# LoRA kernel: first load moved to a hand-kept semaphore and the two critical sections merged into one

A Trainium2 kernel in Tile, reviewed for correctness before it was run.

## The reference

~~~python
import numpy as np
def setup_inputs():
    batch, seq, d_model, r = 16, 512, 768, 16
    return {
        "x": np.random.randn(batch, seq, d_model).astype(np.float32),
        "A": np.random.randn(d_model, r).astype(np.float32) * 0.1,
        "B": np.random.randn(r, d_model).astype(np.float32) * 0.1,
        "scale": 0.5,
    }
def reference(x: np.ndarray, A: np.ndarray, B: np.ndarray, scale: float) -> np.ndarray:
    lora = np.matmul(np.matmul(x, A), B)
    return (x + scale * lora).astype(np.float32)
import numpy as _np_drawn
_drawn = setup_inputs
def setup_inputs():
    _np_drawn.random.seed(5108608)
    return _drawn()
~~~

## The kernel before

This version passed the check below.

~~~python
from contextlib import ExitStack
import concourse.bass as bass
import concourse.tile as tile
from concourse import bass_utils, mybir
from concourse.bass import ds, ts
from concourse._compat import with_exitstack
MM_DT = mybir.dt.float16
PARTS = [8, 8, 16, 16, 16]
GROUP = 8
SUB = 4
APART = 4
SETS, SET = 3, 4
@with_exitstack
def tile_lora_fused_kernel(
    ctx: ExitStack,
    tc: tile.TileContext,
    x: bass.AP,
    A: bass.AP,
    B: bass.AP,
    scale: bass.AP,
    out: bass.AP,
):
    nc = tc.nc
    fp32 = mybir.dt.float32
    P = 128
    Q = 32
    NQ = P // Q
    x2 = x.flatten_outer_dims()
    out2 = out.flatten_outer_dims()
    T, D = x2.shape
    R = A.shape[1]
    NC = D // 64
    NG = sum(PARTS) // GROUP
    PAIRS = GROUP // 2
    assert sum(PARTS) * P == T and NG * GROUP == sum(PARTS)
    sc = float(scale)
    def sb(name, shape, dtype):
        return nc.alloc_sbuf_tensor(name, shape, dtype).ap()
    def ps(name, shape):
        return nc.alloc_psum_tensor(name, shape, fp32).ap()
    ROOM = sum(PARTS[:-1])
    x_all = sb("x_sb", [P, ROOM, D], fp32)
    a_rows = sb("a_rows", [P, 64 * R], fp32)
    a_t = sb("a_t", [P, 2, R, Q], fp32)
    w_one = sb("w_one", [Q, NC, 2, R], MM_DT)
    b_rows = sb("b_rows", [P, D], fp32)
    b_half = sb("b_half", [P, D], MM_DT)
    pick = sb("pick", [P, NQ, Q], MM_DT)
    w_bd = sb("w_bd", [P, NC, 2, P], MM_DT)
    b_mm = sb("b_mm", [P, D], MM_DT)
    xn = sb("xn", [P, GROUP, D], MM_DT)
    xt = sb("xt", [P, GROUP, D], MM_DT)
    y_bd = sb("y_bd", [P, GROUP, P], MM_DT)
    lora = [ps(f"lora_ps{i}", [P, 2, D]) for i in range(2)]
    y_ps = ps("ps_yt", [P, GROUP, Q])
    sems = []
    def sem(name):
        sems.append(nc.alloc_semaphore(name))
        return sems[-1]
    parts = []
    where = []
    tok = 0
    for i, S in enumerate(PARTS):
        parts.append(tok)
        where += [(i, s) for s in range(S)]
        tok += S * P
    def memory(t2, i, s, n):
        S = PARTS[i]
        return t2[ds(parts[i], S * P), :].rearrange("(p s) d -> p s d", s=S)[:, ds(s, n), :]
    def held(i, s, n):
        return tiles(where.index((i, s)), n)
    def tiles(t, n):
        return x_all[:, ds(t % ROOM, n), :]
    LOADS = [
        (0, 0, 2), (0, 2, 6), (1, 0, 8), (2, 0, 8), (2, 8, 8), (3, 0, 16), (4, 0, 8), (4, 8, 8)
    ]
    s_load = [sem(f"s_load{k}") for k in range(len(LOADS))]
    def load_of(t):
        i, s = where[t]
        return next(k for k, ld in enumerate(LOADS) if ld[0] == i and ld[1] <= s < ld[1] + ld[2])
    assert SETS * SET == NC
    s_a, s_b = sem("s_a"), sem("s_b")
    s_ready, s_brows, s_pick = sem("s_ready"), sem("s_brows"), sem("s_pick")
    s_w, s_bh, s_bp, s_bm = sem("s_w"), sem("s_bh"), sem("s_bp"), sem("s_bm")
    s_first, s_narrow, s_turned, s_taken = sem("s_first"), sem("s_narrow"), sem("s_turned"), sem("s_taken")
    s_y, s_spread, s_lora = sem("s_y"), sem("s_spread"), sem("s_lora")
    s_free = [sem(f"s_free{p}") for p in range(PAIRS)]
    s_out0, s_out1, s_raise = sem("s_out0"), sem("s_out1"), sem("s_raise")
    s_sum, s_out = tc.alloc_semaphore("s_sum"), tc.alloc_semaphore("s_out")
    MMS = 2 * NC
    STORES = [(0, 0, 8), (1, 0, 8), (2, 0, 16), (3, 0, 16), (4, 0, 16)]
    STORED = [where.index((i, s + n - 1)) // GROUP for i, s, n in STORES]
    def load(k):
        ld = LOADS[k]
        return nc.sync.dma_start(out=held(*ld), in_=memory(x2, *ld))
    load(0)
    def section_of_pool():
        return tc.tile_critical(sync_engine=mybir.EngineType.Pool, no_gpsimd_drain=True)
    def sync_first(e):
        load(1).then_inc(s_load[1], 16)
        e.wait_ge(s_ready, 1)
        blocks = A.rearrange("(c e) r -> c (e r)", e=64)
        for c in range(SETS):
            e.dma_start(
                out=a_rows[c : SET * SET : SET, :], in_=blocks[ds(c * SET, SET), :]
            ).then_inc(s_a, 16)
        e.wait_ge(s_brows, 1)
        e.dma_start(out=b_rows[0 : R * APART : APART, :], in_=B).then_inc(s_b, 16)
        for k in range(2, len(LOADS) - 2):
            load(k).then_inc(s_load[k], 16)
    def on_sync(e):
        def summed(k):
            e.wait_ge(s_sum, k + 1)
            if STORED[k] + 1 < NG:
                e.sem_inc(s_free[PAIRS - 1], 1)
        def store(k, done):
            st = STORES[k]
            e.dma_start(out=memory(out2, *st), in_=held(*st)).then_inc(done, 16)
        for p in range(2, PAIRS):
            e.sem_inc(s_free[p], 1)
        summed(0)
        summed(1)
        e.wait_ge(s_lora, 2 * PAIRS + 2)
        store(0, s_out0)
        store(1, s_out1)
        e.wait_ge(s_out0, 16)
        load(len(LOADS) - 2).then_inc(s_load[-2], 16)
        e.wait_ge(s_out1, 16)
        load(len(LOADS) - 1).then_inc(s_load[-1], 16)
        for k in range(2, len(STORES)):
            summed(k)
            if k == 2:
                e.wait_ge(s_raise, 6)
            if k + 1 < len(STORES):
                store(k, s_out)
    here = set()
    def narrowed(e, copy, g, first, n=SUB):
        t = g * GROUP + first
        for k in dict.fromkeys(load_of(t + k) for k in range(n)):
            if k and (e, k) not in here:
                here.add((e, k))
                e.wait_ge(s_load[k], 16)
        if g:
            e.wait_ge(s_taken, g)
        ins = copy(out=xn[:, ds(first, n), :], in_=tiles(t, n))
        ins.then_inc(s_narrow if g else s_first if first else s_a, 1)
    def gpsimd_first(e):
        e.memset(a_rows[0:Q], 0.0).then_inc(s_ready, 1)
        e.memset(b_rows, 0.0).then_inc(s_brows, 1)
        e.memset(pick, 0.0).then_inc(s_pick, 1)
        e.memset(w_bd.rearrange("p c k m -> p (c k m)").bitcast(fp32), 0.0)
        e.memset(y_bd.rearrange("p s m -> p (s m)").bitcast(fp32), 0.0).then_inc(s_ready, 1)
        e.wait_ge(s_pick, 1)
        e.affine_select(
            out=pick, in_=pick, compare_op=mybir.AluOpType.not_equal, fill=1.0, base=0,
            pattern=[[0, NQ], [-APART, Q]], channel_multiplier=1,
        ).then_inc(s_pick, 1)
    def on_gpsimd(e):
        narrowed(e, e.tensor_copy, 0, 0, SUB // 2)
        e.wait_ge(s_pick, 2)
        e.wait_ge(s_b, 16)
        e.tensor_copy(out=b_half, in_=b_rows).then_inc(s_bh, 1)
        e.wait_ge(s_ready, 3)
        e.tensor_copy(
            out=w_one.rearrange("i (c e) k r -> i c e (k r)", c=SETS),
            in_=a_t[0:Q].rearrange("i k r (e c) -> i c e (k r)", c=SET)[:, 0:SETS, 0:SET, :],
        ).then_inc(s_w, 1)
        e.wait_ge(s_w, 1)
        for b in range(NQ):
            e.tensor_copy(
                out=w_bd[ds(b * Q, Q), :, :, ds(b * Q, R)], in_=w_one
            ).then_inc(s_w, 1)
            e.wait_ge(s_w, b + 2)
        for g in range(1, NG):
            narrowed(e, e.tensor_copy, g, SUB)
    def on_scalar(e):
        narrowed(e, e.copy, 0, SUB // 2, SUB // 2)
        narrowed(e, e.copy, 0, SUB)
        e.wait_ge(s_bp, 1)
        e.copy(out=b_mm, in_=lora[0][:, 0, :]).then_inc(s_bm, 1)
        for g in range(NG):
            if g + 1 < NG:
                narrowed(e, e.copy, g + 1, 0)
            e.wait_ge(s_y, g + 1)
            for b in range(NQ):
                q = ds(b * Q, Q)
                last = e.mul(out=y_bd[q, :, q], in_=y_ps[q, :, :], mul=sc)
                if b == 0 and g + 1 < NG:
                    last.then_inc(s_narrow, 1)
            last.then_inc(s_spread, 1)
    def on_vector(e):
        e.wait_ge(s_a, SETS * 16 + 1)
        e.transpose(
            out=a_t[0:Q].rearrange("i k r c -> i (k r) c"),
            in_=a_rows[0:Q].rearrange("c (i k r) -> c (k r) i", k=2, r=R),
        ).then_inc(s_ready, 1)
        def turned(first, n):
            ts = [v[:, ds(first, n), :].bitcast(fp32) for v in (xt, xn)]
            return e.transpose(out=ts[0], in_=ts[1])
        def summed(g, p):
            xs = tiles(g * GROUP + 2 * p, 2)
            e.wait_ge(s_lora, g * PAIRS + p + 1)
            ins = e.tensor_tensor(out=xs, in0=xs, in1=lora[p % 2], op=mybir.AluOpType.add)
            if p + 1 == PAIRS and g in STORED:
                ins.then_inc(s_sum, 1)
            elif g + 1 < NG or p + 2 < PAIRS:
                ins.then_inc(s_free[p], 1)
        for h in range(2):
            e.wait_ge(s_first, h + 1)
            ins = turned(h * SUB, SUB)
        ins.then_inc(s_turned, 1)
        for g in range(NG):
            if g + 1 < NG:
                e.wait_ge(s_narrow, 3 * (g + 1))
                turned(0, GROUP).then_inc(s_turned, 1)
            for p in range(PAIRS):
                summed(g, p)
    def on_tensor(e):
        xv = xt.rearrange("p s (c j k) -> p s c j k", c=NC, k=2)
        def projected(first, last):
            for m in range(first, last):
                c, k = divmod(m, 2)
                mm = e.matmul(
                    y_ps, w_bd[:, c, k, :], xv[:, :, c, :, k],
                    start=(m == 0), stop=(m == MMS - 1),
                )
                if m == 0:
                    mm.then_inc(s_turned, -1)
                if m == 1:
                    mm.then_inc(s_taken, 1)
                if m == MMS - 1:
                    mm.then_inc(s_y, 1)
        def raised(p):
            if p == 0:
                e.wait_ge(s_spread, 1)
            free = s_free[(p + 2) % PAIRS]
            e.wait_ge(free, 1)
            t = lora[p % 2]
            mms = []
            for k in range(2):
                for n0, w in ((0, 512), (512, 256)) if k == 0 else ((0, 256), (256, 512)):
                    mms.append(e.matmul(
                        t[:, k, ds(n0, w)], y_bd[:, 2 * p + k, :], b_mm[:, ds(n0, w)],
                        start=True, stop=True,
                    ))
            if p == 0:
                mms[0].then_inc(s_raise, 1)
                mms[2].then_inc(s_spread, -1)
            mms[1].then_inc(free, -1)
            mms[-1].then_inc(s_lora, 1)
        e.wait_ge(s_pick, 2)
        e.wait_ge(s_bh, 1)
        for n0, w in ((0, 512), (512, 256)):
            last = e.matmul(
                lora[0][:, 0, ds(n0, w)], pick.rearrange("p b r -> p (b r)"),
                b_half[:, ds(n0, w)], start=True, stop=True,
            )
        last.then_inc(s_bp, 1)
        e.wait_ge(s_w, 1 + NQ)
        e.wait_ge(s_turned, 1)
        projected(0, MMS)
        e.wait_ge(s_bm, 1)
        with e.Fori(0, NG - 1):
            raised(0)
            raised(1)
            e.wait_ge(s_turned, 1)
            projected(0, MMS // 2)
            raised(2)
            raised(3)
            projected(MMS // 2, MMS)
        for p in range(PAIRS):
            raised(p)
    with section_of_pool():
        sync_first(nc.sync)
        gpsimd_first(nc.gpsimd)
    section = ExitStack()
    section.enter_context(section_of_pool())
    on_sync(nc.sync)
    on_gpsimd(nc.gpsimd)
    on_scalar(nc.scalar)
    on_vector(nc.vector)
    on_tensor(nc.tensor)
    nums = [s.num for s in sems]
    assert nums == list(range(nums[0], nums[0] + len(nums)))
    nc.gpsimd.wait_ge(s_sum, len(STORED))
    nc.gpsimd.sem_clear(range(nums[0], nums[-1] + 1))
    section.close()
    with tc.tile_critical(sync_engine=mybir.EngineType.PE, no_gpsimd_drain=True) as so_far:
        nc.tensor.wait_ge(s_out, (len(STORES) - 3) * 16)
    last = nc.sync.dma_start(out=memory(out2, *STORES[-1]), in_=held(*STORES[-1]))
    tc.add_manual_dep(
        last.ins, so_far.name,
        mybir.DependencyInfo(mybir.DependencyClass.NoSync, mybir.DependencyReason.SCHED_ONLY),
    )
_INS = ['x', 'A', 'B', 'scale']
_OUTS = [((16, 512, 768), 'float32')]
_NUMBERS = {'scale': 0.5}
def kernel(**inputs):
    import numpy as _np
    import concourse.bacc as _bacc
    import concourse.tile as _tile
    from concourse import mybir as _mybir
    from concourse.bass_utils import run_bass_kernel_spmd as _run
    nc = _bacc.Bacc("TRN2", target_bir_lowering=False, num_devices=1)
    arrays, args = {}, []
    for name in _INS:
        if name in _NUMBERS:
            args.append(_NUMBERS[name])
            continue
        a = _np.ascontiguousarray(inputs[name])
        if a.dtype.kind in "iu":
            a = a.astype(_np.int64)
        arrays[f"in_{name}_dram"] = a
        args.append(nc.dram_tensor(f"in_{name}_dram", a.shape, _mybir.dt.from_np(a.dtype), kind="ExternalInput").ap())
    for i, (shape, dtype) in enumerate(_OUTS):
        dt = _mybir.dt.from_np(_np.dtype(dtype))
        args.append(nc.dram_tensor(f"out_{i}_dram", shape, dt, kind="ExternalOutput").ap())
    with _tile.TileContext(nc) as tc:
        tile_lora_fused_kernel(tc, *args)
    r = _run(nc, [arrays], core_ids=[0])
    got = tuple(r.results[0][f"out_{i}_dram"] for i in range(len(_OUTS)))
    return got[0]
~~~

## The change

The first load of `x` is taken out of Tile's own bookkeeping and reports on `s_load[0]`, so that only the engine that needs tiles 0 and 1 waits for it. A no-dependency group and a Pool `nop` declared as its fence let the section start before the load has landed. The setup section for Sync and Pool is then folded into the main section, which removes one section boundary. All loads now go through one `load(k)` that attaches its own increment.

~~~diff
--- before.py
+++ after.py
@@ -91,14 +91,25 @@
     STORES = [(0, 0, 8), (1, 0, 8), (2, 0, 16), (3, 0, 16), (4, 0, 16)]
     STORED = [where.index((i, s + n - 1)) // GROUP for i, s, n in STORES]
     def load(k):
         ld = LOADS[k]
-        return nc.sync.dma_start(out=held(*ld), in_=memory(x2, *ld))
-    load(0)
-    def section_of_pool():
-        return tc.tile_critical(sync_engine=mybir.EngineType.Pool, no_gpsimd_drain=True)
-    def sync_first(e):
-        load(1).then_inc(s_load[1], 16)
+        return nc.sync.dma_start(out=held(*ld), in_=memory(x2, *ld)).then_inc(s_load[k], 16)
+    first = load(0)
+    tc.no_tile_sem_insts.add(first.ins.name)
+    tc.add_to_no_dep_group("first", first.ins)
+    begun = nc.gpsimd.nop()
+    tc.declare_fence(begun.ins, group="first")
+    section = ExitStack()
+    section.enter_context(tc.tile_critical(sync_engine=mybir.EngineType.Pool, no_gpsimd_drain=True))
+    def on_sync(e):
+        def summed(k):
+            e.wait_ge(s_sum, k + 1)
+            if STORED[k] + 1 < NG:
+                e.sem_inc(s_free[PAIRS - 1], 1)
+        def store(k, done):
+            st = STORES[k]
+            e.dma_start(out=memory(out2, *st), in_=held(*st)).then_inc(done, 16)
+        load(1)
         e.wait_ge(s_ready, 1)
         blocks = A.rearrange("(c e) r -> c (e r)", e=64)
         for c in range(SETS):
             e.dma_start(
@@ -106,28 +117,20 @@
             ).then_inc(s_a, 16)
         e.wait_ge(s_brows, 1)
         e.dma_start(out=b_rows[0 : R * APART : APART, :], in_=B).then_inc(s_b, 16)
         for k in range(2, len(LOADS) - 2):
-            load(k).then_inc(s_load[k], 16)
-    def on_sync(e):
-        def summed(k):
-            e.wait_ge(s_sum, k + 1)
-            if STORED[k] + 1 < NG:
-                e.sem_inc(s_free[PAIRS - 1], 1)
-        def store(k, done):
-            st = STORES[k]
-            e.dma_start(out=memory(out2, *st), in_=held(*st)).then_inc(done, 16)
+            load(k)
         for p in range(2, PAIRS):
             e.sem_inc(s_free[p], 1)
         summed(0)
         summed(1)
         e.wait_ge(s_lora, 2 * PAIRS + 2)
         store(0, s_out0)
         store(1, s_out1)
         e.wait_ge(s_out0, 16)
-        load(len(LOADS) - 2).then_inc(s_load[-2], 16)
+        load(len(LOADS) - 2)
         e.wait_ge(s_out1, 16)
-        load(len(LOADS) - 1).then_inc(s_load[-1], 16)
+        load(len(LOADS) - 1)
         for k in range(2, len(STORES)):
             summed(k)
             if k == 2:
                 e.wait_ge(s_raise, 6)
@@ -136,16 +139,16 @@
     here = set()
     def narrowed(e, copy, g, first, n=SUB):
         t = g * GROUP + first
         for k in dict.fromkeys(load_of(t + k) for k in range(n)):
-            if k and (e, k) not in here:
+            if (e, k) not in here:
                 here.add((e, k))
                 e.wait_ge(s_load[k], 16)
         if g:
             e.wait_ge(s_taken, g)
         ins = copy(out=xn[:, ds(first, n), :], in_=tiles(t, n))
         ins.then_inc(s_narrow if g else s_first if first else s_a, 1)
-    def gpsimd_first(e):
+    def on_gpsimd(e):
         e.memset(a_rows[0:Q], 0.0).then_inc(s_ready, 1)
         e.memset(b_rows, 0.0).then_inc(s_brows, 1)
         e.memset(pick, 0.0).then_inc(s_pick, 1)
         e.memset(w_bd.rearrange("p c k m -> p (c k m)").bitcast(fp32), 0.0)
@@ -154,9 +157,8 @@
         e.affine_select(
             out=pick, in_=pick, compare_op=mybir.AluOpType.not_equal, fill=1.0, base=0,
             pattern=[[0, NQ], [-APART, Q]], channel_multiplier=1,
         ).then_inc(s_pick, 1)
-    def on_gpsimd(e):
         narrowed(e, e.tensor_copy, 0, 0, SUB // 2)
         e.wait_ge(s_pick, 2)
         e.wait_ge(s_b, 16)
         e.tensor_copy(out=b_half, in_=b_rows).then_inc(s_bh, 1)
@@ -269,13 +271,8 @@
             raised(3)
             projected(MMS // 2, MMS)
         for p in range(PAIRS):
             raised(p)
-    with section_of_pool():
-        sync_first(nc.sync)
-        gpsimd_first(nc.gpsimd)
-    section = ExitStack()
-    section.enter_context(section_of_pool())
     on_sync(nc.sync)
     on_gpsimd(nc.gpsimd)
     on_scalar(nc.scalar)
     on_vector(nc.vector)
~~~

## The check

The check is the build for the chip, then a run in the instruction-level simulator with its race detector on. The run must end, and the outputs must be finite and agree with the reference within bounds. The ways it can end:

A. it passes
B. a data race: two accesses to the same memory (SBUF, PSUM or DRAM) that nothing orders
C. a semaphore race: a wait that different increments can meet, or an increment or clear that is not ordered with a wait and can change what the wait sees
D. deadlock or hang: instructions wait on each other for ever, whether the build finds the cycle, the simulator stops, or the run times out
E. NaN or inf turns up in an output or on the way
F. wrong values: finite, but they differ from the reference by more than the check allows
G. a read of memory that was never written or still holds another tile's data, or an access out of bounds
H. the build refuses the kernel: no space, an operand or instruction that the hardware rules do not allow, or a check of the builder such as low-precision accumulation
I. the chip stops the program with an error

## The review, before the run

**The first load.** `load(0)` writes `x_all[0:2]`. The old version skipped the wait (`if k and (e, k) not in here`) because Tile made the section wait. Now `load` ends in `.then_inc(s_load[k], 16)` and the test is `if (e, k) not in here`.
- Only Pool reads tiles 0 and 1 early, in `narrowed(e, e.tensor_copy, 0, 0, SUB // 2)`. `load_of(0)` and `load_of(1)` are both 0, so it waits for `s_load[0]` at 16.
- Scalar's two group-0 pieces cover tiles 2-3 and 4-7, all load 1, and wait for `s_load[1]`.
- Vector overwrites tiles 0-1 in `summed(0, 0)`. It has already passed `e.wait_ge(s_a, SETS * 16 + 1)`. The 49 is three DMAs of 16 plus Pool's copy, so all four must have landed, and Pool's copy follows the load.
- `load(6)` reuses slots 0-7 only after `s_out0`.

**What the removed boundary ordered.** Each setup product needs another path.
- `a_rows`: memset, `s_ready` 1, Sync DMAs, `s_a` 49, Vector's transpose.
- `b_rows`: memset, `s_brows`, DMA, `s_b` 16, Pool's `b_half` copy, `s_bh`, TensorE.
- `pick`: memset, `s_pick` 1, `affine_select`, `s_pick` 2. TensorE waits for 2.
- `w_bd`: its memset carries no increment. The `y_bd` memset behind it on Pool does, and Pool waits for `s_ready` 3 before the block copies. The Trainium skill's GPSIMD page says each core takes instructions in its own order and completion needs all eight cores. Completion of the later memset therefore covers the earlier one.
- `y_bd`: the same wait for 3, then `s_w` 5 to TensorE, then `s_y` to Scalar's first write.

**Semaphore counts.**
- `s_ready` totals 3: two memsets and Vector's transpose. Vector's increment cannot meet Sync's wait for 1, because it needs `s_a` 49. That needs the DMAs Sync issues after the wait.
- `s_first` is 1 then 2, both from Scalar.
- `s_w` is 1 + 4.
- `s_free[2]` and `s_free[3]` still receive one credit each from Sync, now after loads 2-5 are issued. `raised(0)` and `raised(1)` take them. Vector's own increments on those semaphores come only after the credit is spent.
- `s_load[0]` was already in `sems`, so the numbers stay contiguous. It gets 16 once and is waited for once on Pool, the engine that later runs `sem_clear`.
- The clear still follows `s_sum` 5. Sync's wait for `s_raise` precedes its later `s_free[3]` credit, which the last groups need.

**Deadlock.** Sync waits only for Pool memsets before the loads of `A` and `B` and loads 2 to 5. Pool waits for `s_load[0]`, issued before the section, then `s_b`, then `s_ready` 3. Pool's `s_a` increment precedes that last wait in program order, so Vector is not held in a cycle.

**Python and scope.** The name `first` is shadowed only by parameters. `section` is entered before the functions are defined, but every call falls inside it. `first.ins` needs `then_inc` to return the instruction; chaining makes that likely, though no earlier line used its result.

**Numerics and layout.** No operand, dtype, PSUM bank or matmul flag changed.

**Least trusted place.** This is `tc.no_tile_sem_insts.add(first.ins.name)`, `tc.add_to_no_dep_group("first", first.ins)` and `tc.declare_fence(begun.ins, group="first")`. If Tile still made the section, the fence or the final store depend on `first` itself, it would wait for a count that is never raised, or refuse the build. The three calls fit together, though. The load raises no Tile semaphore, and later users of `x_all` depend on the fence instead. The fence is a bare `nop` that waits for nothing, so the real order rests on `s_load[0]`, checked above. `first` is also ready from the start and traced ahead of the section, so Sync should issue it first.

Chances: A 0.72, B 0.05, C 0.05, D 0.07, E 0.01, F 0.01, G 0.02, H 0.06, I 0.01.

Forecast: A

## The result

The version passed the check. It also gave the right result on a Trainium2 chip.

## An earlier try

An earlier version of this change deadlocked:

~~~text
DeadlockException: Deadlock detected!
simulate(): machine quiescent with 20 timeline(s) still parked — deadlock:
  core 0 I-112: parked on SemWait { wait: SyncWait { sync_type: semaphore, id: 102, ant_name: Some("s_load2"), wait_mode: sem_ge_imm, wait_value: Some(16), wait_reg: None }, receive_overhead_ns: 8 }
  core 0 I-132: parked on SemWait { wait: SyncWait { sync_type: semaphore, id: 101, ant_name: Some("s_load1"), wait_mode: sem_ge_imm, wait_value: Some(16), wait_reg: None }, receive_overhead_ns: 8 }
  core 0 I-133: parked on DeviceAcquire { device: Engine { engine: Activation, component: WAIT_STAGE }, role: OTHER, parts: DeviceParts { mask: 65535, mode: 0 } }
  core 0 I-135: parked on DeviceAcquire { device: Engine { engine: Activation, component: WAIT_STAGE }, role: OTHER, parts: DeviceParts { mask: 65535, mode: 0 } }
  core 0 I-137: parked on DeviceAcquire { device: Engine { engine: Activation, component: WAIT_STAGE }, role: OTHER, parts: DeviceParts { mask: 65535, mode: 0 } }
  core 0 I-199: parked on SemWait { wait: SyncWait { sync_type: semaphore, id: 117, ant_name: Some("s_first"), wait_mode: sem_ge_imm, wait_value: Some(1), wait_reg: None }, receive_overhead_ns: 7 }
[cut]
~~~

From that version to this one:

~~~diff
--- before.py
+++ after.py
@@ -92,12 +92,23 @@
     STORED = [where.index((i, s + n - 1)) // GROUP for i, s, n in STORES]
     def load(k):
         ld = LOADS[k]
-        return nc.sync.dma_start(out=held(*ld), in_=memory(x2, *ld))
-    load(0)
-    def section_of_pool():
-        return tc.tile_critical(sync_engine=mybir.EngineType.Pool, no_gpsimd_drain=True)
-    def sync_first(e):
-        pass
+        return nc.sync.dma_start(out=held(*ld), in_=memory(x2, *ld)).then_inc(s_load[k], 16)
+    first = load(0)
+    tc.no_tile_sem_insts.add(first.ins.name)
+    tc.add_to_no_dep_group("first", first.ins)
+    begun = nc.gpsimd.nop()
+    tc.declare_fence(begun.ins, group="first")
+    section = ExitStack()
+    section.enter_context(tc.tile_critical(sync_engine=mybir.EngineType.Pool, no_gpsimd_drain=True))
+    def on_sync(e):
+        def summed(k):
+            e.wait_ge(s_sum, k + 1)
+            if STORED[k] + 1 < NG:
+                e.sem_inc(s_free[PAIRS - 1], 1)
+        def store(k, done):
+            st = STORES[k]
+            e.dma_start(out=memory(out2, *st), in_=held(*st)).then_inc(done, 16)
+        load(1)
         e.wait_ge(s_ready, 1)
         blocks = A.rearrange("(c e) r -> c (e r)", e=64)
         for c in range(SETS):
@@ -107,15 +118,7 @@
         e.wait_ge(s_brows, 1)
         e.dma_start(out=b_rows[0 : R * APART : APART, :], in_=B).then_inc(s_b, 16)
         for k in range(2, len(LOADS) - 2):
-            pass
-    def on_sync(e):
-        def summed(k):
-            e.wait_ge(s_sum, k + 1)
-            if STORED[k] + 1 < NG:
-                e.sem_inc(s_free[PAIRS - 1], 1)
-        def store(k, done):
-            st = STORES[k]
-            e.dma_start(out=memory(out2, *st), in_=held(*st)).then_inc(done, 16)
+            load(k)
         for p in range(2, PAIRS):
             e.sem_inc(s_free[p], 1)
         summed(0)
@@ -124,9 +127,9 @@
         store(0, s_out0)
         store(1, s_out1)
         e.wait_ge(s_out0, 16)
-        load(len(LOADS) - 2).then_inc(s_load[-2], 16)
+        load(len(LOADS) - 2)
         e.wait_ge(s_out1, 16)
-        load(len(LOADS) - 1).then_inc(s_load[-1], 16)
+        load(len(LOADS) - 1)
         for k in range(2, len(STORES)):
             summed(k)
             if k == 2:
@@ -137,14 +140,14 @@
     def narrowed(e, copy, g, first, n=SUB):
         t = g * GROUP + first
         for k in dict.fromkeys(load_of(t + k) for k in range(n)):
-            if k and (e, k) not in here:
+            if (e, k) not in here:
                 here.add((e, k))
                 e.wait_ge(s_load[k], 16)
         if g:
             e.wait_ge(s_taken, g)
         ins = copy(out=xn[:, ds(first, n), :], in_=tiles(t, n))
         ins.then_inc(s_narrow if g else s_first if first else s_a, 1)
-    def gpsimd_first(e):
+    def on_gpsimd(e):
         e.memset(a_rows[0:Q], 0.0).then_inc(s_ready, 1)
         e.memset(b_rows, 0.0).then_inc(s_brows, 1)
         e.memset(pick, 0.0).then_inc(s_pick, 1)
@@ -155,7 +158,6 @@
             out=pick, in_=pick, compare_op=mybir.AluOpType.not_equal, fill=1.0, base=0,
             pattern=[[0, NQ], [-APART, Q]], channel_multiplier=1,
         ).then_inc(s_pick, 1)
-    def on_gpsimd(e):
         narrowed(e, e.tensor_copy, 0, 0, SUB // 2)
         e.wait_ge(s_pick, 2)
         e.wait_ge(s_b, 16)
@@ -270,11 +272,6 @@
             projected(MMS // 2, MMS)
         for p in range(PAIRS):
             raised(p)
-    with section_of_pool():
-        sync_first(nc.sync)
-        gpsimd_first(nc.gpsimd)
-    section = ExitStack()
-    section.enter_context(section_of_pool())
     on_sync(nc.sync)
     on_gpsimd(nc.gpsimd)
     on_scalar(nc.scalar)
~~~

## Which parts matter

Each of these was run through the same check:

- the change without its part at lines 110 to 118 (from `load(k).then_inc(s_load[k], 16)`) of the kernel before: deadlocked ("DeadlockException: Deadlock detected! / simulate(): machine quiescent with 30 timeline(s) still parked — deadlock: /   core 0 I-101: parked on DeviceAcquire { device: Engine { engine: Pool, component: WAIT_STAGE }, role: OTHER, parts: DeviceParts { mask: 65535, mode: 0 } }")
- the change without its part at lines 127 to 129 (from `load(len(LOADS) - 2).then_inc(s_load[-2], 16)`) of the kernel before: was refused by the build ("AssertionError: I-80: 2 semaphore updates (s_load6, s_load6) on one instruction; bass accepts 1. s_load6 would not mean that the data has landed. Put s_load6 on a later instruction that waits for s_load6. /   line 316, in kernel: tile_lora_fused_kernel(tc, *args) /   line 275, in tile_lora_fused_kernel: on_sync(nc.sync)")

## Why

The check passed with its race detector on. Both surroundings of the change, the hand-kept first load and the merged section, therefore hold in that run.

**The first load.** `load(0)` writes tiles 0 and 1 of `x_all`. Its only early reader is Pool, in `narrowed(e, e.tensor_copy, 0, 0, SUB // 2)`. The test is now `if (e, k) not in here`, so Pool executes `e.wait_ge(s_load[k], 16)` with `k` equal to 0.

Vector first overwrites those tiles in `summed(0, 0)`. It has then passed `e.wait_ge(s_a, SETS * 16 + 1)`. The 49 is the whole sum of three DMAs of 16 and Pool's copy, so a partial DMA count cannot stand in for that copy.

Keeping `if k and` would leave Pool's copy without a written wait for the load, as the code puts none on the fence `nop`. That slip was not run.

**The merged section.** The dropped boundary was not the only order between the setup and the main work.
- `a_rows` goes through `s_ready`, `s_a` and the wait for 49.
- `b_rows` goes through `s_brows`, `s_b` and `s_bh`.
- `pick` is awaited at 2 by TensorE.
- The memsets of `w_bd` and `y_bd` are covered by Pool's `e.wait_ge(s_ready, 3)`, which comes before the block copies. TensorE then needs `s_w` at 5.

**Every load must still be traced.** Two deadlocks show what happens otherwise.

In the earlier try, `sync_first` holds `pass` where `load(1)` belongs, and the loop over loads 2 to 5 also holds `pass`. Nothing raises those five semaphores. The message shows waits parked on `s_load1` and `s_load2` for 16, and one on `s_first` for 1. The last follows from the first, since both increments of `s_first` come from Scalar copies of tiles that load 1 brings.

In the run without lines 110 to 118, the text `def on_sync(e):` stays in the middle. It makes a second function of the same name, which replaces the first before `on_sync(nc.sync)` is called. `load(1)`, the loads of `A` and `B` and loads 2 to 5 are then never traced. The simulator stopped with 30 timelines parked.

**One increment per load.** `load` now ends in `.then_inc(s_load[k], 16)`, so every call site that had its own had to drop it. The run without lines 127 to 129 kept `load(len(LOADS) - 2).then_inc(s_load[-2], 16)`. The build refused it: "2 semaphore updates (s_load6, s_load6) on one instruction; bass accepts 1".

**Credits and the clear.** Sync still gives `s_free[2]` and `s_free[3]` one starting credit each, after loads 2 to 5 are issued. `s_free[3]` receives 1 at the start, 4 from Sync after the stored groups 0, 1, 3 and 5, and 3 from Vector in groups 2, 4 and 6. That is 8, against 8 takes by `raised(1)`. Loads 6 and 7 reuse slots 0 to 7 and 8 to 15 only after `s_out0` and `s_out1`.

**Not settled.** No run leaves out `tc.no_tile_sem_insts.add(first.ins.name)`, `tc.add_to_no_dep_group("first", first.ins)` or `tc.declare_fence(begun.ins, group="first")`. The pass shows that the three work together, and not which of them is needed. The failing runs concern missing or doubled increments, so they do not test the fence.

## On a chip

The version also gave the right result on a Trainium2 chip, but one right result does not prove the order under every DMA timing. The order itself rests on the code, which waits for the full 16 on `s_load[0]` and the full 49 on `s_a`. The Trainium skill's DMA page says that only the full count means the data has landed. Nothing shown repeats the chip run.

## The review in hindsight

The forecast of A was right. The deciding step was following tiles 0 and 1 from `load(0)` to Pool's wait on `s_load[0]`, then to Vector's wait for 49, and giving each product of the dropped section its own semaphore path.

The least trusted place was the trio of fence calls, and the review closed it by plausibility ("The three calls fit together, though"). The pass bears this out, but no run takes the trio apart. The doubt over `first.ins` after a chained `then_inc` was settled by the build.

One check is not on the record. The review gave H 0.06 without stating that each of these loads takes one semaphore update. With the increment moved into `load(k)`, each call site had to be searched for a leftover `then_inc`; the diff shows all of them gone, and the refused run shows that one would have been enough.

## What to carry to other kernels

When an increment moves into a helper, visit every caller: a leftover `then_inc` is a second update on one instruction, and the build refused it here. When setup code is folded into another function, check that no second `def` of the same name replaces the first and that every load that raises an awaited semaphore is still traced; both deadlocks here came from loads that were never issued. When a section boundary is removed, write down for each buffer made before it the semaphore that now orders it.
